# A change to a kernel

A Trainium2 kernel in raw Bass. Each change is traced through the code before it is run; then its result is given, and at the end why.

## The inputs

From the reference program:

~~~python
D_MODEL = 1024
BATCH = 1
SEQ = 256
DEPTH = 1
HEAD_DIM = 64
SB_HEADS = 8
MB_HEADS = 8
SB_WIDTH = SB_HEADS * HEAD_DIM
MB_WIDTH = MB_HEADS * HEAD_DIM
SB_QBLOCK = 128
MB_BLOCK = 256
MB_TOPK = 3
MB_QCHUNK = 64
REL_BUCKETS = 32
REL_MAX_DIST = 128
IN_WIDTH = 3 * SB_WIDTH + 3 * MB_WIDTH + 2 * D_MODEL
N_EXPERTS = 64
N_GROUPS = 8
TOPK_GROUPS = 4
TOPK_EXPERTS = 8
EXPERT_FF = 256
SHARED_FF = 256
ROUTED_SCALE = 2.5
MOE_ROW_BLOCK = 256
N_MOD = 6
EPS = 1e-6
NEG = -1e30
D_CONV = D_MODEL
CONV_WIDTH = 3
MLA_HEADS = 8
QK_NOPE = 128
QK_ROPE = 64
V_HEAD = 128
Q_LORA = 256
KV_LORA = 128
ROPE_THETA = 10000.0
Q_BLOCK = 128
MEM_LEN = 256
MEM_HEADS = 4
MEM_HEAD_DIM = D_MODEL // MEM_HEADS
N_EXPERTS_2 = 16
EXPERT_FF_2 = 1024
CAPACITY_FACTOR = 2
IN_COLS = 3 * D_CONV + Q_LORA + KV_LORA + QK_ROPE + 2 * D_MODEL
_drawn_inputs = setup_inputs
def setup_inputs(seed=0):
    out = dict(first_inputs(seed))
    for name, value in second_inputs(seed + 1).items():
        if name != "x":
            out[name + "_2"] = value
    return out
def setup_inputs(seed=0):
    import zlib
    import numpy as np
    out = dict(_drawn_inputs(seed))
    spreads = {}
    factors = {'norm_mix_g_2': 2.917,
     'conv_b_2': 4.249,
     'q_norm_g_2': 8.0,
     'kv_norm_g_2': 8.0,
     'b_gate_2': 8.0,
     'norm_mem_g_2': 8.0,
     'norm_memkv_g_2': 8.0,
     'norm_moe_g_2': 10.209,
     'norm_final_g_2': 8.031}
    for name, (base, spread) in spreads.items():
        noise = np.random.default_rng([zlib.crc32(name.encode()), seed]).standard_normal(out[name].shape)
        drawn = base * np.exp(spread * noise) if base else spread * noise
        out[name] = __import__('jax').numpy.asarray(drawn.astype(out[name].dtype))
    for name, factor in factors.items():
        out[name] = (out[name] * factor).astype(out[name].dtype)
    return out
~~~

## The kernel

This version passes the check below. Parts that the changes do not touch are left out, as marked.

~~~python
import math
from contextlib import ExitStack
import numpy as np
import concourse.bass as bass
from concourse import mybir
F32 = mybir.dt.float32
F32R = mybir.dt.float32r
I32 = mybir.dt.int32
ALU = mybir.AluOpType
ACT = mybir.ActivationFunctionType
AX = mybir.AxisListType.X
P = 128
D = 1024
KT = D // P
# ... lines 15 to 25 left out
PLANNED = 68
EXTRA = T * TOPK // 32
# ... lines 28 to 32 left out
PIECE_AT = {_p: _u for _u, _p in enumerate((10, 11, 13, 14, 16, 17, 19, 20))}
# ... lines 34 to 39 left out
E2, FF2, CAP2 = 16, 1024, 32
# ... lines 41 to 44 left out
RING, SLOT = 6, 4096
# ... lines 46 to 49 left out
for _name, _rows in (("c", 8), ("b_ada", 48), ("norm1_g", 8), ("norm2_g", 8), ("final_g", 8), ("norm_mix_g_2", 8),
                     ("norm_mem_g_2", 8), ("norm_memkv_g_2", 8), ("norm_moe_g_2", 8), ("norm_final_g_2", 8)):
    VEC[_name] = (sum(n for _, n in VEC.values()), _rows)
VEC2 = {}
for _name, _rows in (("b_gate_2", 16), ("conv_w_2", 24), ("conv_b_2", 8), ("q_norm_g_2", 2), ("kv_norm_g_2", 1),
                     ("rel_bias", 8)):
    VEC2[_name] = (sum(n for _, n in VEC2.values()), _rows)
# ... lines 57 to 65 left out
    before = (r[:, None] < r[None, :]).astype(np.float32)
# ... lines 67 to 75 left out
    half = MLA_ROPE // 2
# ... lines 77 to 109 left out
ADA_ORDER = (0, 2, 1, 3) + tuple(range(ADA_FIRST, ADA))
# ... lines 111 to 129 left out
SLOT_A, NA = slots_of(CHUNKS_A, 0)
# ... lines 131 to 133 left out
SPLIT = [("a", n) for n, c in enumerate(CHUNKS_A) if c[0] not in WHOLE] + \
        [("b", n) for n, c in enumerate(CHUNKS_B) if c[0] not in WHOLE]
SPLIT_AT = {x: k for k, x in enumerate(SPLIT)}
# ... lines 137 to 164 left out
for _name in JOBS + JOBS2:
    if _name in PLACED:
        AT[_name] = (PLACED[_name], sum(b == PLACED[_name] for b, _ in AT.values()))
# ... lines 168 to 170 left out
    AT[_name] = (_next % BANKS, sum(b == _next % BANKS for b, _ in AT.values()))
# ... lines 172 to 175 left out
def build(nc, a, out):
    ctx = ExitStack()
    with ctx:
# ... lines 179 to 183 left out
        sb("ring_place", [P, RING * SLOT + 8])
        ring_place += -ring_place % 32
        ring = nc.alloc_sbuf_tensor_at("ring", [P, RING, SLOT], F32, offset=ring_place)
        ring_r = nc.alloc_sbuf_tensor_at("ring_r", [P, RING, SLOT], F32R, offset=ring_place)
        NBUF, BUF = 13, KT * T
        sb("arena_place", [P, NBUF * BUF])
        place = nc.sbuf_base - NBUF * BUF * 4
        arena = nc.alloc_sbuf_tensor_at("arena", [P, NBUF * BUF], F32, offset=place)
        arena_r = nc.alloc_sbuf_tensor_at("arena_r", [P, NBUF * BUF], F32R, offset=place)
# ... lines 193 to 199 left out
        psum = ctx.enter_context(nc.psum_tensor("psum", [P, 8, 512], F32))
        bias_table = nc.dram_tensor("bias_table", (HEADS, PAD), F32, kind="Internal").ap()
        def buf(i, n=BUF, off=0):
            return arena[:, i * BUF + off:i * BUF + off + n]
        def buf_r(i, n=BUF, off=0):
            return arena_r[:, i * BUF + off:i * BUF + off + n]
# ... lines 206 to 208 left out
        before = cst[:, C_BEFORE:C_BEFORE + P]
        after = cst[:, C_AFTER:C_AFTER + P]
# ... lines 211 to 263 left out
        xg = buf(3, KT * P).rearrange("p (k c) -> p k c", k=KT)
# ... lines 265 to 269 left out
        sil2 = buf(4, 256, 1024)
# ... lines 271 to 295 left out
        aT2 = [buf(3, 256, 1024 + 256 * e).rearrange("p (k c) -> p k c", c=CAP2) for e in range(4)]
# ... lines 297 to 305 left out
        PART_AT = {x: i for i, x in enumerate(PARTS)}
# ... lines 307 to 361 left out
        p2_ready, gathered2, g2_copied, pwT2_done, pwT2_copied, gu2_copied, turned2, sil2_ready, aT2_ready, y20_copied, y21_copied, scattered2 = (
# ... lines 363 to 374 left out
        def where(chunk_id):
            part, n = chunk_id
            chunks, at, base, loads = (CHUNKS_A, SLOT_A, 0, load_a) if part == "a" else (CHUNKS_B, SLOT_B, NA, load_b)
            s = at[n] % RING
            return s, loads[s], 16 * sum(pieces(chunks[m]) for m in range(n + 1) if at[m] % RING == s)
        def pieces(spec):
            return 2 if spec[:3] == ("w_in_2", 3072, 512) else 1
        added = [buf(11, SLOT), buf(9, SLOT)]
        ORDER2 = (0, 1, "first added", "second added", 2, 3, 4, 5)
        once = buf(5, SLOT)
        parted = (buf(8), buf(1))
        LAST_ROWS = 22
        ONCE, PARTED = RING2, RING2 + 1
        def slot2(c, first):
            if first and c == ONCE:
                return once, load_once, 0
            if first and c == PARTED:
                return None, load_parted, 0
            j = ORDER2[(c - 2 * (not first or c > PARTED)) % RING2]
            if j == "first added":
                return added[0], load_x[0], 0
            if j == "second added":
# ... lines 397 to 407 stand in the diff
            return ring[:, s, c], ring_r[:, s, c], ring_r[:, (s + 1) % RING, c]
        @block.sync
        def _(sp):
            def load(ap, spec, done):
                name, c0, cols, k = spec
                if spec[:3] == ("w_in_2", 3072, 512):
                    dst = ap.rearrange("p (k c) -> p k c", k=k)
                    src = a[name][0].rearrange("(k p) c -> p k c", p=P)
                    sp.dma_start(dst[:, :, 0:448], src[:, :, 3072:3520]).then_inc(done, 16)
                    sp.dma_start(dst[:, :, 448:512], src[:, :, 3456:3520]).then_inc(done, 16)
                elif name == "shared_gate":
                    dst = ap[:, 0:KT * FF1].rearrange("p (k f) -> p k f", k=KT)
                    sp.dma_start(dst, a["w_gate_sh"][0].rearrange("(k p) f -> p k f", p=P)).then_inc(done, 16)
                elif spec == CHUNKS_A[IN_A[0]]:
                    dst = ap.rearrange("p (k c) -> p k c", k=k)
                    for h, landed in enumerate((first_in, done)):
                        sp.dma_start(dst[:, 4 * h:4 * h + 4, :], a[name][0, 512 * h:512 * h + 512, 0:cols].rearrange("(k p) c -> p k c", p=P))\
                          .then_inc(landed, 16)
                else:
                    sp.dma_start(ap[:, 0:k * cols].rearrange("p (k c) -> p k c", k=k),
                                 a[name][0, :, c0:c0 + cols].rearrange("(k p) c -> p k c", p=P)).then_inc(done, 16)
            sp.dma_start(vec[:, :], a["vectors"]).then_inc(vec_in, 16)
            sp.dma_start(xT, a["x_columns"].rearrange("p (k t) -> p k t", t=T)).then_inc(x_in, 16)
            for n, spec in enumerate(CHUNKS_A):
# ... lines 432 to 436 left out
            def memory_weights(c, halves=()):
                if c:
                    sp.wait_ge(kv_made, 2 * c)
                for h in range(2) if c else halves:
                    src = a["w_mem_kv_2"][0, 512 * h:512 * h + 512, 512 * c:512 * c + 512]
                    sp.dma_start(kv_w[c][h], src.rearrange("(k p) c -> p k c", p=P))\
# ... lines 443 to 454 left out
            def gate_or_up(m, w, e0, e1, i=0):
# ... lines 456 to 459 left out
                dst = ring[:, (NA + c) % RING, :].rearrange("p (e k) -> p e k", e=2)
                for j, e in enumerate((e0, e1)):
                    sp.dma_start(dst[:, j], a[w][0, e].rearrange("(p k) f -> p (k f)", p=P)).then_inc(done, 16)
            def down(m, e0, e1, i=0):
# ... lines 464 to 467 left out
                dst = ring[:, (NA + c) % RING, :].rearrange("p (e k) -> p e k", e=2)
                for j, e in enumerate((e0, e1)):
                    sp.dma_start(dst[:, j], a["w_down_e"][0, e].rearrange("(p k) f -> p (k f)", p=P)).then_inc(done, 16)
# ... lines 471 to 474 left out
            def quad(m, e, i=0):
                for g, w in enumerate(("w_gate_e", "w_up_e")):
# ... lines 477 to 480 left out
            def experts(col, n):
                at = lambda j: slice(col + j, col + j + 1) if isinstance(col, int) else bass.ds(col + j, 1)
# ... lines 483 to 488 left out
            sp.wait_ge(table_ready, 1)
            for j in range(4):
                pair(6 + 3 * j, [sp.value_load(tab_i[0:1, 4 + 2 * j + h:5 + 2 * j + h], min_val=0, max_val=E1 - 1) for h in range(2)])
            memory_weights(0, (1,))
            for i in range(ROUNDS1):
                es = experts(i * 8 + 12, 8)
                pair(18 + i * 12, es[0:2])
                pair(21 + i * 12, es[2:4])
                quad(24 + i * 12, es[4:8])
            extra = sp.value_load(tab_i[0:1, PLANNED + EXTRA:PLANNED + EXTRA + 1], min_val=0, max_val=EXTRA // 4)
            turns = sp.snap(extra + 1)
            with sp.Fori(0, turns) as i:
                quad(STEADY, experts(i * 4 + (PLANNED - 4), 4), i * 6)
            for n, spec in enumerate(CHUNKS_B):
                m = SLOT_B[n] - NA
                if m < RING:
                    sp.wait_ge(used_a, turns * 6 + (NU + STEADY + m - RING + 1))
                else:
                    sp.wait_ge(used_b, m - RING + 1)
                load(ring[:, SLOT_B[n] % RING, :], spec, load_b[SLOT_B[n] % RING])
# ... lines 509 to 518 stand in the diff
                    if c < LAST_ROWS:
                        dst = place.rearrange("p (e k) -> p e k", e=2)
                        for j in range(2):
                            sp.dma_start(dst[:, j], rows(2 * (c % 2) + j).rearrange("(p k) f -> p (k f)", k=2)).then_inc(landed, 16)
                    else:
                        dst = place.rearrange("p (e f) -> p e f", e=4)
                        for j in range(4):
                            sp.dma_start(dst[:, j], rows(j).rearrange("(p k) f -> p k f", k=2)[:, c % 2]).then_inc(landed, 16)
            for c in range(24):
                if c == ONCE:
                    full(sp, "mla3")
                elif c == PARTED:
                    full(sp, "gN3")
                elif c > PARTED:
                    sp.wait_ge(used_b, NB + c - RING2 - 1 + 2 * (c > 2 * RING2 + 1))
                elif ORDER2[c] in ("first added", "second added"):
                    full(sp, "mO3")
                else:
                    sp.wait_ge(used_b, NB + ORDER2[c] - RING + 1)
                expert2(c, 0, True)
            with sp.Fori(0, TURNS2 - 1) as i:
                for c in range(24):
                    sp.wait_ge(used_b, i * 24 + (NB + 24 + c - RING2 + 1))
                    expert2(c, i, False)
            for j in range(4):
                t, half = j // 2, slice(512 * (j % 2), 512 * (j % 2) + 512)
                evacuated(sp, f"oN{j}")
                sp.dma_start(out[0, t * P:(t + 1) * P, half], oN[:, t, half]).then_inc(out_done, 16)
            sp.wait_ge(out_done, 64)
        def arrived(eng, chunk_id):
            _, done, value = where(chunk_id)
            eng.wait_ge(done, value)
        def arrived_moe1(eng, m, i=None):
            s = (NA + m) % RING
            base = sum(pieces(CHUNKS_A[n]) for n in range(len(CHUNKS_A)) if SLOT_A[n] % RING == s)
            count = 16 * (base + sum(DMAS[m % RING:m + 1:RING]))
# ... lines 555 to 562 stand in the diff
                eng.wait_ge(landed, 16 * (base + same(True, c + 1)))
        @block.gpsimd
        def _(pool):
            pool.dma_start(onehot[0:32, :], a["buckets"]).then_inc(tables_in, 16)
            pool.dma_start(rbias[:, :], a["router_bias"][0:1, :].to_broadcast([P, E1])).then_inc(tables_in, 16)
            pool.wait_ge(bias_staged, 2)
            pool.dma_start(bias_table, bias_st).then_inc(bias_out, 16)
            pool.wait_ge(bias_out, 16)
            arrived(pool, ("a", IN_A[0]))
            for p in range(P):
                pool.dma_start(biasT[p:p + 1], bias_table[:, P - 1 - p:P - 1 - p + T].unsqueeze(0)).then_inc(bias_in, 16)
            evacuated(pool, "in9_1")
            pool.dma_start(xT, a["x_columns"].rearrange("p (k t) -> p k t", t=T)).then_inc(again_in, 16)
            pool.wait_ge(at_exp, HEADS)
            pool.dma_start(wr1, a["w_router"][0].rearrange("(k p) e -> p k e", p=P)).then_inc(wr1_in, 16)
            full(pool, f"av{PAIRS - 1}")
            pool.dma_start(order, a["order"]).then_inc(order_in, 16)
            pool.wait_ge(scattered, 4)
            pool.dma_start(rope, a["rope"]).then_inc(rope_in, 16)
            pool.wait_ge(x_low, 4 * PART_AT["yn"] + 4)
            evacuated(pool, "mix0")
            pool.dma_start(wr2, a["w_router_2"][0].rearrange("(k p) e -> p k e", p=P)).then_inc(wr2_in, 16)
        @block.scalar
        def _(act):
            A = nc.scalar.activation
            def copy_out(name, dst, src=None):
                src = full(act, name) if src is None else src
                frees(A(dst, src, ACT.Copy), name)
# ... lines 591 to 610 left out
            def x_high_part(name, half):
                for q in (4 * half, 4 * half + 2):
                    k = slice(q, q + 2)
# ... lines 614 to 616 left out
            A(csil, vcols("c"), ACT.Silu).then_inc(csil_ready, 1)
# ... lines 618 to 713 left out
            for j in range(4):
# ... lines 715 to 718 left out
                dst = hN_hi[:, t, :].rearrange("p (k c) -> p c k", k=KT)[:, 64 * half:64 * half + 64, :]
                A(dst, full(act, nm).rearrange("p (c k) -> p c k", k=KT), ACT.Copy).then_inc(hn_high, 1)
            frees(A(shg_s, full(act, "shg").rearrange("p (k t) -> p k t", t=T), ACT.Silu), "shg")
# ... lines 722 to 725 left out
            def moe1_pass(p, m, gu, j, i3=0, i12=0, late=0):
# ... lines 727 to 732 left out
                A(sil1, psum[:, 6, 0:256], ACT.Silu).then_inc(sil_ready, 1)
# ... lines 734 to 738 left out
                if u is not None:
# ... lines 740 to 764 left out
            def squares_of_x(j, done, dst=sq[1]):
                A(dst[:, 2 * j:2 * j + 2, :], xT[:, 2 * j:2 * j + 2, :], ACT.Square).then_inc(done, 1)
# ... lines 767 to 831 left out
            for i, g in enumerate((g_conv, g_mla)):
# ... lines 833 to 878 left out
            copy_out("mP3", at_pT[1])
            memory_high(2)
            memory_high(3)
            for j in range(4):
                act.wait_ge(u6_ready, j + 1)
                squares_of_x(j, mo_squares, sq[0])
            row_rstd_act(1)
            act.wait_ge(at_max, 2 * HEADS + MEMH + 1)
            for t in range(TT):
                ins = A(rt2[:, t, :], bank("route2")[:, t * E2:(t + 1) * E2], ACT.Exp, bias=mx2[:, 0, t:t + 1],
                        scale=row_rstd[:, t:t + 1], accum_out=sm2[:, 0, t:t + 1])
            frees(ins, "route2")
            for j in range(4):
                nm = f"gN{j}"
                t, half = j // 2, j % 2
                dst = hN[:, t, :].rearrange("p (k c) -> p c k", k=KT)[:, 64 * half:64 * half + 64, :]
                frees(A(dst, full(act, nm).rearrange("p (c k) -> p c k", k=KT), ACT.Copy, scale=row_rstd[:, t:t + 1]), nm)
            act.sem_inc(y20_copied, 1)
            with act.Fori(0, TURNS2) as i:
                for e in range(4):
                    act.wait_ge(used_b, i * 24 + (NB + 4 * e + 4))
# ... lines 900 to 907 stand in the diff
            for j in range(4):
                act.wait_ge(acc_read, 5 + j)
                A(sq[1][:, 2 * j:2 * j + 2, :], xT[:, 2 * j:2 * j + 2, :], ACT.Square).then_inc(act_squares, 1)
                if j < 2:
                    ins = A(hT[:, j, :], xT[:, j, :], ACT.Copy, scale=vcol("norm_final_g_2", j))
            ins.then_inc(gained, 1)
            act.wait_ge(row_mean, 3)
            A(rstd_col, rstd_col, ACT.Sqrt).then_inc(row_step, 1)
            act.wait_ge(row_ready, 3)
            for j in (1, 3):
                frees(A(oN[:, j // 2, 512:D], full(act, f"oN{j}"), ACT.Copy, scale=rstd_col[:, j // 2:j // 2 + 1]), f"oN{j}")
        @block.vector
        def _(dve):
            V = nc.vector
            steps = [0]
            def step(ins):
                ins.then_inc(dve_step, 1)
                steps[0] += 1
                return steps[0]
            def after_step(n=None):
                dve.wait_ge(dve_step, steps[0] if n is None else n)
# ... lines 929 to 935 left out
            def x_low_part(name, half):
                hi, lo = PARTS[name]
                for q in (4 * half, 4 * half + 2):
                    k = slice(q, q + 2)
# ... lines 940 to 946 left out
            def squares(src, sqb, j, gain_sq=None):
                if gain_sq is None:
                    k = slice(2 * j, 2 * j + 2)
                    V.tensor_tensor(sqb[:, k, :], src[:, k, :], src[:, k, :], ALU.mult).then_inc(squares_ready, 1)
                    return
                for k in (2 * j, 2 * j + 1):
                    ins = V.scalar_tensor_tensor(sqb[:, k, :], src[:, k, :], gain_sq[:, k:k + 1], src[:, k, :], ALU.mult, ALU.mult)
# ... lines 954 to 960 left out
            def scaled(n, dst, src, gain):
                dve.wait_ge(rstd_ready, n + 1)
                for k in range(KT):
                    ins = V.scalar_tensor_tensor(dst[:, k, :], src[:, k, :], gain(k), rstd_of(n), ALU.mult, ALU.mult)
# ... lines 965 to 979 left out
            for j in range(4):
                k = slice(2 * j, 2 * j + 2)
                step(V.tensor_tensor(hT[:, k, :], xT[:, k, :], rstd_of(1).unsqueeze(1).to_broadcast([P, 2, T]), ALU.mult))
            NF = 4 * ADA_FIRST
            for half in range(2):
# ... lines 985 to 988 left out
                h = slice(4 * half, 4 * half + 4)
# ... lines 990 to 1168 left out
            for t in range(TT):
                e = slice(t * E1, (t + 1) * E1)
# ... lines 1171 to 1176 left out
            for t in range(TT):
                e = slice(t * E1, (t + 1) * E1)
# ... lines 1179 to 1187 left out
            def item_part(w, nm):
                ps = full(dve, nm)[:, 0:TT * (PLANNED + EXTRA)].rearrange("p (t s) -> p t s", t=TT)
                dst = items[:, w, :, 0:PLANNED + EXTRA]
                frees(V.tensor_scalar(dst, ps, -FAR, None, ALU.add) if w == 0 else V.tensor_copy(dst, ps), nm)
# ... lines 1192 to 1196 left out
            def onehots(parts):
                for col0, kind, c0 in parts:
# ... lines 1199 to 1219 left out
            E = slice(0, E1)
# ... lines 1221 to 1284 left out
            def gather_copy(n, width, c0, count):
                dve.wait_ge(gathered, count)
                b = psum[:, 4 + 3 * (n % 2), :]
                if width == T:
                    dst, src = xg1[:, 2 * n:2 * n + 2, c0:c0 + T], b.rearrange("p (k c) -> p k c", k=2)
                else:
                    dst, src = xg1[:, n, c0:c0 + width], b[:, 0:width]
                V.tensor_copy(dst, src).then_inc(g_copied, 1)
# ... lines 1293 to 1296 left out
            def moe1_pass(p, j, i3=0, copies=None, turn=None):
# ... lines 1298 to 1312 left out
                if turn is not None:
# ... lines 1314 to 1358 left out
            def add_accumulated(j, gate):
                if gate is None:
# ... lines 1361 to 1363 left out
                for m in (2 * j, 2 * j + 1):
                    ps = psum[:, m // 2, (m % 2) * T:(m % 2) * T + T]
                    if gate is None:
# ... lines 1367 to 1370 left out
            def gained_pair(src, gain, j, done):
                for k in (2 * j, 2 * j + 1):
                    ins = V.tensor_scalar(hT[:, k, :], src[:, k, :], gain(k), None, ALU.mult)
                ins.then_inc(done, 1)
            def low_pair(name, j):
                hi, lo = PARTS[name]
                k = slice(2 * j, 2 * j + 2)
# ... lines 1378 to 1408 left out
            def scaled_out(name, dst, by):
                ps = full(dve, name).rearrange("p (k t) -> p k t", t=T)
                frees(V.tensor_tensor(dst, ps, by.unsqueeze(1).to_broadcast([P, 2, T]), ALU.mult), name)
# ... lines 1412 to 1438 left out
            for j in range(3):
                ps = full(dve, f"rot{j}")
                ms = (4 + 2 * j, 5 + 2 * j) if j < 2 else (3,)
                for n, m in enumerate(ms):
# ... lines 1443 to 1447 left out
                for n, m in enumerate(ms):
# ... lines 1449 to 1451 left out
            def softmax_max(name, h, scale=None):
# ... lines 1453 to 1455 left out
                if scale is None:
# ... lines 1457 to 1567 left out
            for h in range(MEMH):
                ps = full(dve, f"mO{h}").rearrange("p (k t) -> p k t", t=T)
                dve.wait_ge(x_high, 4 * PART_AT["mo"] + h + 1)
                k = slice(2 * h, 2 * h + 2)
# ... lines 1572 to 1597 left out
            for r in range(CAP2 // 8):
# ... lines 1599 to 1606 left out
            dve.sem_inc(route_ready, 1)
            step(V.tensor_tensor(items[:, 1, :, 0:E2], rt2, sel2.rearrange("p (t e) -> p t e", t=TT), ALU.mult))
            ps = full(dve, "rank2")
            frees(V.scalar_tensor_tensor(rk[:, 0:TT * E2], ps[:, 0:TT * E2], FAR, sel2, ALU.add, ALU.mult), "rank2")
            evacuated(dve, "rank2")
            after_step()
            step(V.tensor_scalar(items[:, 0, :, 0:E2], rk[:, 0:TT * E2].rearrange("p (t e) -> p t e", t=TT), -FAR, None, ALU.add))
            after_step()
            for ahead in (g2_copied, aT2_ready, y21_copied):
                dve.sem_inc(ahead, 1)
            with dve.Fori(0, TURNS2) as i:
                dve.wait_ge(pwT2_done, i + 1)
                for t in range(TT):
                    for j in range(4):
                        c = slice(CAP2 * j, CAP2 * (j + 1))
                        ins = V.tensor_scalar(Pg[:, t, c], iota[:, 0:CAP2], items[:, 0, t, bass.ds(i * 4 + j, 1)], None, ALU.is_equal)
                ins.then_inc(p2_ready, 1)
                for t in range(TT):
                    for j in range(4):
                        r = items[:, 0, t, bass.ds(i * 4 + j, 1)]
                        w = items[:, 1, t, bass.ds(i * 4 + j, 1)]
                        c = slice(CAP2 * j, CAP2 * (j + 1))
                        ins = V.tensor_scalar(Pw[:, t, c], iota[:, 0:CAP2], r, w, ALU.is_equal, ALU.mult)
                ins.then_inc(pw2_ready, 1)
                for q in range(4):
                    dve.wait_ge(gathered2, i * 4 + (q + 1))
                    b = psum[:, 4, 256 * (q % 2):256 * (q % 2) + 256]
                    V.tensor_copy(xg[:, 2 * q:2 * q + 2, :], b.rearrange("p (k c) -> p k c", k=2)).then_inc(g2_copied, 1)
                dve.wait_ge(pwT2_done, i + 2)
# ... lines 1636 to 1644 stand in the diff
                V.tensor_copy(y_s[:, 512:D], psum[:, 7, :]).then_inc(y21_copied, 1)
            for j in range(4):
                add_accumulated(j, None)
            dve.wait_ge(acc_read, 8)
            for k in range(2, KT):
                ins = V.tensor_scalar(hT[:, k, :], xT[:, k, :], vcol("norm_final_g_2", k), None, ALU.mult)
            ins.then_inc(dve_gained, 1)
            frees(V.tensor_copy(rstd_of(7), full(dve, "ms7")[:, 0:T]), "ms7")
            frees(V.tensor_scalar(rstd_col, full(dve, "row7")[:, 0:TT], 1.0 / D, EPS, ALU.mult, ALU.add), "row7")
            evacuated(dve, "row7")
            dve.sem_inc(row_mean, 1)
            dve.wait_ge(row_step, 3)
            V.reciprocal(rstd_col, rstd_col).then_inc(row_ready, 1)
            dve.wait_ge(row_ready, 3)
            for j in (0, 2):
                ps = full(dve, f"oN{j}")
                frees(V.tensor_scalar(oN[:, j // 2, 0:512], ps, rstd_col[:, j // 2:j // 2 + 1], None, ALU.mult), f"oN{j}")
        @block.tensor
        def _(pe):
            mm = nc.tensor.matmul
            turn = nc.tensor.transpose
# ... lines 1666 to 1674 left out
            def product(ps_of, w, x, arriving=None, gives=None):
# ... lines 1676 to 1678 left out
                for k in range(nk):
                    if (k0 + k) % 2 == 0:
                        pe.wait_ge(x_low, 4 * PART_AT[name] + (k0 + k) // 2 + 1)
                        if arriving is not None:
                            pe.wait_ge(w_low, 4 * arriving + k // 2 + 1)
                    for i, (a_, b_) in enumerate(((w[0], hi), (w[0], lo), (w[1], hi))):
                        ins = ps_of(a_, b_, k, k == 0 and i == 0, k == nk - 1 and i == 2)
                        if gives is not None and k == 0 and i == 0:
                            ins.then_inc(*gives)
                return ins
            def project(name, w, x, m, arriving=None, gives=None):
                ps = start(name)
                for t in range(2):
                    c = slice((m + t) * P, (m + t + 1) * P)
                    ins = product(lambda a_, b_, k, first, last: mm(ps[:, t * T:(t + 1) * T], a_[:, k, c], b_[:, k, :],
                                                                    start=first, stop=last), w, x, None if t else arriving,
                                  None if t else gives)
                done(ins, name)
            def half_project(ps, w, x, m, t):
                c = slice(m * P, (m + 1) * P)
                return product(lambda a_, b_, k, first, last: mm(ps[:, t * T:(t + 1) * T], a_[:, k, c], b_[:, k, :],
                                                                 start=first, stop=last, skip_group_check=True), w, x)
            def project_rows(name, w, x, t, arriving=None, gives=None):
                ps = start(name)
                done(product(lambda a_, b_, k, first, last: mm(ps, b_[:, k, t * P:(t + 1) * P], a_[:, k, :],
                                                               start=first, stop=last), w, x, arriving, gives), name)
            def project_whole(name, w, src, m):
                ps = start(name)
                nk = w.shape[1]
                for t in range(2):
                    for k in range(nk):
                        ins = mm(ps[:, t * T:(t + 1) * T], w[:, k, (m + t) * P:(m + t + 1) * P], src[:, k, :],
# ... lines 1711 to 1748 left out
            def columns(n, place=None, rows=None, gives=None):
                evacuated(pe, f"ada{n}")
                place = psum[:, 7, 4 * ADA_ORDER[n]:4 * ADA_ORDER[n] + 4] if place is None else place
                rows = ada_rows[n % 2] if rows is None else rows
                for b in range(4):
                    ins = mm(place[:, b:b + 1], rows[:, b * P:(b + 1) * P], sel_col, start=True, stop=True)
                    if gives is not None and b == 0:
                        ins.then_inc(*gives)
                return ins
            def modulation(n, place, gives=None):
                w = chunk_a(place, 512)
# ... lines 1760 to 1762 left out
                for k in range(2):
                    for q in range(4):
                        ins = mm(ps[32 * q:32 * q + 32, :], cs32[:, 2 * q + k, :], w[:, 2 * q + k, :],
                                 start=(k == 0), stop=(k == 1))
                        if gives is not None and k == 0 and q == 0:
# ... lines 1768 to 1779 left out
            def norm_total(name, part):
                evacuated(pe, f"ms{name}")
                done(mm(start(f"sum{name}")[:, 0:T], ones, part, start=True, stop=True), f"sum{name}")
# ... lines 1783 to 1792 left out
            def project_by_halves(w):
                hi, lo = PARTS["h1"]
                for half in range(2):
                    for j in range(2):
                        name = f"in0_{j}"
                        ps = bank(name) if half else start(name)
                        for t in range(2):
                            c = slice((2 * j + t) * P, (2 * j + t + 1) * P)
                            for k in range(4 * half, 4 * half + 4):
# ... lines 1802 to 1804 left out
                                for i, (a_, b_) in enumerate(((w[0], hi), (w[0], lo), (w[1], hi))):
# ... lines 1806 to 1810 left out
            for c in range(6):
# ... lines 1812 to 1830 left out
                for i, n in enumerate(ADA_BEHIND.get(c, ())):
# ... lines 1832 to 1839 left out
            def attend(p):
# ... lines 1841 to 1843 left out
                for b, pr in ((0, sc_a), (1, sc_pT)):
                    o = b * T
                    for t in range(TT):
                        for i in range(2):
                            v = V1[:, t, b * 512 + (2 * p + i) * HD:b * 512 + (2 * p + i + 1) * HD]
                            src, dst = (pr[:, i, 0:T], (o, o + T)) if t == 0 else (pr[:, i, T:W3], (o + P, o + T))
                            ins = mm(ps[64 * i:64 * i + 64, dst[0]:dst[1]], v, src, start=(t == 0), stop=(t == 1), skip_group_check=True)
                done(ins, f"av{p}")
            halves = (slice(0, 64), slice(64, 128))
            for p in range(PAIRS):
                start(f"zz{p}")
                q, k = [QK[r, p, :] for r in halves], [QK[r, 4 + p, :] for r in halves]
# ... lines 1856 to 1863 left out
                q, k = [QK[r, 8 + p, :] for r in halves], [QK[r, 12 + p, :] for r in halves]
# ... lines 1865 to 1893 left out
            def branch(name, w, k0, m, ks, arriving=None, gives=None):
                hi, lo = (part[:, k0:k0 + 4, :] for part in PARTS["O"])
                ps = start(name) if ks[0] == 0 else bank(name)
                for t in range(2):
                    c = slice((m + t) * P, (m + t + 1) * P)
                    for k in ks:
                        if t == 0 and arriving is not None:
                            pe.wait_ge(w_low, 4 * arriving + k + 1)
                        evacuated(pe, f"av{k}")
                        for i, (a_, b_) in enumerate(((w[0], hi), (w[0], lo), (w[1], hi))):
                            ins = mm(ps[:, t * T:(t + 1) * T], a_[:, k, c], b_[:, k, :], start=(t == 0 and k == 0 and i == 0),
                                     stop=(k == 3 and i == 2), skip_group_check=True)
                            if gives is not None and t == 0 and k == ks[0] and i == 0:
# ... lines 1907 to 1944 left out
            def logits(name, parts, n, col):
                evacuated(pe, parts)
# ... lines 1947 to 1950 left out
            def whole_piece(ps, w, src, piece):
                t, half = piece // 2, piece % 2
                for k in range(4 * half, 4 * half + 4):
                    ins = mm(ps[:, t * T:(t + 1) * T], w[:, k, t * P:(t + 1) * P], src[:, k, :], start=(k == 0), stop=(k == KT - 1))
# ... lines 1955 to 1988 left out
            for i, src in enumerate((rk, wts)):
                for t in range(TT):
                    ins = turn(ps[0:64, i * T + t * P:i * T + (t + 1) * P], src[:, t * E1:(t + 1) * E1], ident)
# ... lines 1992 to 2015 left out
            def scatter1(j, m0, m1, opens=False):
                for m in range(m0, m1):
                    for y in (y_hi, y_lo):
                        ins = mm(acc(m), y[:, m * P:(m + 1) * P], PT1[j], start=(opens and m % 2 == 0 and y is y_hi), stop=False,
                                 skip_group_check=True)
                return ins
            def gather1(n, width, c0):
                nk = 2 if width == T else 1
                for k in range(nk):
                    for t in range(TT):
                        for h in (hN_hi, hN_lo):
                            kk = nk * n + k
                            ins = mm(psum[:, 4 + 3 * (n % 2), k * width:(k + 1) * width], h[:, t, kk * P:(kk + 1) * P],
                                     Pg1[:, t, c0:c0 + width], start=(t == 0 and h is hN_hi), stop=(t == TT - 1 and h is hN_lo))
# ... lines 2030 to 2055 left out
            def moe1_pass(p, m, j, kind, prev, i3=0, turn_i=None, copied=None, nxt=None, turned_next=None, late=0):
# ... lines 2057 to 2061 left out
                width = 64 if kind is FULL else 32
# ... lines 2063 to 2065 left out
                if copied is not None:
# ... lines 2067 to 2071 left out
                for g in range(2):
# ... lines 2073 to 2077 left out
                    for k in range(KT):
                        if p == 0 and g == 0 and k % 2 == 0:
                            pe.wait_ge(g_copied, k // 2 + 1)
                        for b, e in enumerate(blocks):
                            c = slice(width * b, width * (b + 1))
# ... lines 2083 to 2085 left out
                if prev is not None:
                    pe.wait_ge(y_copied, i3 + p)
                def gu_turns():
                    pe.wait_ge(gu_copied, i3 + (p + 1))
                    pe.wait_ge(pT_copied, i3 + (p + 1))
                    for b in range(4):
                        src = gu_s[:, 256 * (b // 2) + b % 2:256 * (b // 2) + 256:2]
                        ins = turn(psum[:, 6, b * P:(b + 1) * P], src, ident)
                    ins.then_inc(turned, 1)
                if nxt is None:
                    if prev is not None:
                        scatter1(prev, 0, 4)
                    gu_turns()
                    if prev is not None:
# ... lines 2100 to 2118 left out
                if u is not None:
# ... lines 2120 to 2130 left out
                for half in range(2):
                    if nxt is not None:
                        pe.wait_ge(g_copied, count + (steps - 1 + half))
                    for k in range(2):
                        for b, e in enumerate(blocks):
# ... lines 2136 to 2142 left out
                if turned_next is not None:
# ... lines 2144 to 2160 left out
            for i in range(ROUNDS1):
                last = 12 + KT
                moe1_pass(6, 18 + i * 12, 0, FULL, 2, i * 3, copied=i * KT + last, turned_next=1)
# ... lines 2164 to 2166 left out
                else:
                    moe1_pass(8, 24 + i * 12, 2, QUAD, 1, i * 3, nxt=(i + 5, KT, XW, 0, i * KT + last), turned_next=0)
# ... lines 2169 to 2171 left out
            with pe.Fori(0, turns1) as i:
                last = 12 + KT * ROUNDS1
# ... lines 2174 to 2177 left out
                pe.wait_ge(g_copied, i * 4 + last)
                for q in range(4):
                    if q >= 2:
                        pe.wait_ge(g_copied, i * 4 + (last + q - 1))
                    gather1(q, T, P)
                moe1_pass(PASSES1, STEADY, 2, QUAD, None, i, i, copied=i * 4 + (last + 4), late=1)
# ... lines 2184 to 2190 left out
            for q in range(4):
                pe.wait_ge(x_low, 4 * PART_AT["h4"] + q + 1)
                pe.wait_ge(w_low, 4 * SPLIT_AT[("b", 0)] + q + 1)
                for n, name in enumerate(("cq", "ckv")):
                    for t in range(2):
                        c = slice((2 * n + t) * P, (2 * n + t + 1) * P)
                        for k in (2 * q, 2 * q + 1):
                            for i, (a_, b_) in enumerate(((w[0], hi), (w[0], lo), (w[1], hi))):
# ... lines 2199 to 2258 left out
            for j in range(3):
# ... lines 2260 to 2262 left out
                for n, m in enumerate((4 + 2 * j, 5 + 2 * j) if j < 2 else (3,)):
# ... lines 2264 to 2273 left out
            def latent_scores(p):
                pair = (2 * p, 2 * p + 1)
                ps = [start(f"ls{s}") for s in pair]
                for i, s in enumerate(pair):
# ... lines 2278 to 2280 left out
                for t in range(TT):
                    for i, s in enumerate(pair):
                        r = slice(64 * i, 64 * i + 64)
# ... lines 2284 to 2287 left out
            def latent_turn(h, gives=None):
                pe.wait_ge(at_p_ready, HEADS + h + 1)
                ps = start(f"lp{h}")
                for k in range(TT):
                    for t in range(TT):
                        if gives is not None and k == 0 and t == 1:
# ... lines 2294 to 2296 left out
            def latent_out(h, gives=None):
                ps = start(f"lo{h}")
                evacuated(pe, f"lp{h}")
                for k in range(TT):
                    if gives is not None and k == 1:
# ... lines 2302 to 2348 left out
            def memory_turn(h, gives=None):
                pe.wait_ge(at_p_ready, 2 * HEADS + h + 1)
                ps = start(f"mP{h}")
                for k in range(TT):
                    for t in range(TT):
                        if gives is not None and k == 0 and t == 1:
# ... lines 2355 to 2365 left out
            def memory_project(j, w, heads, gives=None):
                hi, lo = PARTS["mo"]
                ps = start(f"mo{j}") if heads[0] == 0 else bank(f"mo{j}")
                for t in range(2):
                    c = slice((2 * (j % 2) + t) * P, (2 * (j % 2) + t + 1) * P)
                    for k in range(2 * heads[0], 2 * heads[-1] + 2):
                        evacuated(pe, f"mO{k // 2}")
                        for i, (a_, b_) in enumerate(((w[0], hi), (w[0], lo), (w[1], hi))):
                            ins = mm(ps[:, t * T:(t + 1) * T], a_[:, k, c], b_[:, k, :], start=(t == 0 and k == 0 and i == 0),
                                     stop=(k == KT - 1 and i == 2), skip_group_check=True)
                            if gives is not None and t == 0 and k == 2 * heads[0] and i == 0:
# ... lines 2377 to 2435 left out
                    ins = mm(ps[:, t:t + 1], partial6[:, t * P:(t + 1) * P], sel_col, start=True, stop=True)
                done(ins, "row6")
                logits("route2", "logit2", E2, C_SUM2)
            rows_of_h("gN", second_route)
            pe.wait_ge(route_ready, 6)
            ps = start("affT")
            for t in range(TT):
                ins = turn(ps[0:E2, t * P:(t + 1) * P], rt2[:, t, :], ident)
            done(ins, "affT")
            pe.wait_ge(route_ready, 7)
            ps = start("selT")
            for t in range(TT):
                ins = turn(ps[:, t * E2:(t + 1) * E2], rt[0:E2, 512 + t * P:512 + (t + 1) * P], ident[0:E2, 0:E2])
            done(ins, "selT")
            pe.wait_ge(route_ready, 8)
            ps = start("rank2")
            mm(ps[:, 0:E2], before, sel2[:, 0:E2], start=True, stop=True)
            mm(ps[:, E2:2 * E2], ones, sel2[:, 0:E2], start=True, stop=False)
            done(mm(ps[:, E2:2 * E2], before, sel2[:, E2:2 * E2], start=False, stop=True), "rank2")
            for nm in last_uses(opened):
                evacuated(pe, nm)
            for nm in ("gN0", "gN1", "gN2", "gN3"):
                evacuated(pe, nm)
            def gather(q, done_sem):
                for kk in (2 * q, 2 * q + 1):
                    for t in range(TT):
                        ins = mm(psum[:, 4, kk % 4 * P:(kk % 4 + 1) * P], hN[:, t, kk * P:(kk + 1) * P], Pg[:, t, :],
                                 start=(t == 0), stop=(t == TT - 1))
                ins.then_inc(done_sem, 1)
            def weights_turn(done_sem):
                for t in range(TT):
                    ins = turn(psum[:, 6, t * P:(t + 1) * P], Pw[:, t, :], ident)
                ins.then_inc(done_sem, 1)
            def scatter(m0, wT, opens):
                for m in range(m0, m0 + 4):
                    ins = mm(acc(m), y_s[:, m * P:(m + 1) * P], wT, start=(opens and m % 2 == 0), stop=False, skip_group_check=True)
                    if m % 2:
                        ins.then_inc(scattered2, 1)
            pe.sem_inc(pwT2_done, 1)
            pe.sem_inc(scattered2, 4)
            def moe2_turn(i, n):
                pe.wait_ge(p2_ready, i + (n + 1))
                pe.wait_ge(g2_copied, i * 4 + (4 * n + 1))
                gather(0, gathered2)
                pe.wait_ge(pw2_ready, i + (n + 1))
                weights_turn(pwT2_done)
                for e in range(4):
                    b = 5 + 2 * (e % 2)
                    if e == 0:
# ... lines 2485 to 2502 stand in the diff
                        pe.wait_ge(pwT2_copied, i + (n + 1))
                    else:
                        pe.wait_ge(aT2_ready, i * 4 + (4 * n + e + 1))
                    for f in range(4):
                        src = gu2_s[:, 2 * P * (f // 2) + f % 2:2 * P * (f // 2) + 2 * P:2]
                        ins = turn(psum[:, 6, f * P:(f + 1) * P], src, ident)
                    ins.then_inc(turned2, 1)
                pe.wait_ge(aT2_ready, i * 4 + (4 * n + 5))
                def down_products(k, w):
                    for half in range(2):
                        for e in range(4):
                            ins = mm(psum[32 * e:32 * e + 32, 5 + 2 * half, :], aT2[e][:, k, :],
                                     w(e)[:, half * 512:(half + 1) * 512], start=(k == 0), stop=(k == KT - 1))
                        if half == 0 and k == KT - 1:
                            ins.then_inc(y20_done, 1)
                    return ins
                for c in range(16, LAST_ROWS, 2):
                    arrived_moe2(pe, i, c, n)
                    arrived_moe2(pe, i, c + 1, n)
                    pair = [slot2(c + x, not n)[0].rearrange("p (e k f) -> p e k f", e=2, k=2) for x in range(2)]
                    down_products(c - 16, lambda e: pair[e // 2][:, e % 2, 0])
                    down_products(c - 15, lambda e: pair[e // 2][:, e % 2, 1]).then_inc(used_b, 2)
                for c in range(LAST_ROWS, 24):
                    arrived_moe2(pe, i, c, n)
                    w = slot2(c, not n)[0].rearrange("p (e f) -> p e f", e=4)
# ... lines 2528 to 2586 left out
~~~

## The check

Each version is built for the chip and then run in the instruction-level simulator with its race detector on. The run must end, and the outputs must be finite and agree with the reference within bounds. A version can fail by a data race, a semaphore race, a deadlock, NaN or inf, wrong values, a read of memory that it has not written, or a refusal by the build. The simulator fills memory that was never written with NaN and refuses most reads of bytes that still belong to an earlier tile. The race detector takes semaphore waits and drains, with what follows from them, as order. Queue order serves between TensorE's matmuls and transposes, except in the row-tile case below; on another engine it does not order a compute instruction's write after an earlier compute instruction's read, whatever the distance. It also counts as data races, when nothing orders them, two engines on one PSUM bank and 32-partition quadrant, reads included; two matmuls from different row tiles of one tiling mode into one bank and quadrant; and two Pool instructions in which different Q7 cores both read or both write the same 16 partitions, the cores being counted from each operand's start partition. A wait on an engine's compute instruction covers its earlier compute instructions. Most reads of SBUF or PSUM bytes last written under another tensor's name are refused, padding included.

## Change 1, to the kernel above

~~~diff
--- before.py
+++ after.py
@@ -397,11 +397,18 @@
                 return added[1], load_x[1], 0
             s = (NA + NB + j) % RING
             return ring[:, s, :], load_b[s], sum(pieces(CHUNKS_B[m]) for m in range(len(CHUNKS_B)) if SLOT_B[m] % RING == s)
-        def gate_and_up(c, first):
+        def four_rows(c, first):
             if first and c == PARTED:
-                return parted
-            place = slot2(c, first)[0].rearrange("p (g k) -> p g k", g=2)
-            return place[:, 0], place[:, 1]
+                halves = parted
+            else:
+                place = slot2(c, first)[0].rearrange("p (h k) -> p h k", h=2)
+                halves = (place[:, 0], place[:, 1])
+            halves = [h.rearrange("p (k f) -> p k f", k=2) for h in halves]
+            return [halves[k // 2][:, k % 2, :] for k in range(4)]
+        def parts(c, first):
+            if c >= 16:
+                return 2 if c < LAST_ROWS else 4
+            return 2 if first and c == PARTED else 1
         def split_views(k, q):
             s = where(SPLIT[k])[0]
             c = slice(q * SLOT // 4, (q + 1) * SLOT // 4)
@@ -509,10 +516,14 @@
             def expert2(c, i, first):
                 place, landed, _ = slot2(c, first)
                 if c < 16:
-                    dst = gate_and_up(c, first)
-                    for g, w in enumerate(("w_exp_gate_2", "w_exp_up_2")):
-                        src = a[w][0, i * 4 + (c // 4 + 4 * (not first))].rearrange("(p k) f -> p (k f)", p=P)
-                        sp.dma_start(dst[g], src[:, (c % 4) * 2 * FF2:((c % 4) + 1) * 2 * FF2]).then_inc(landed, 16)
+                    w = "w_exp_gate_2" if c % 4 < 2 else "w_exp_up_2"
+                    src = a[w][0, i * 4 + (c // 4 + 4 * (not first))].rearrange("(p k) f -> p (k f)", p=P)
+                    f0 = c % 2 * SLOT
+                    if place is None:
+                        for h in range(2):
+                            sp.dma_start(parted[h], src[:, f0 + h * BUF:f0 + (h + 1) * BUF]).then_inc(landed, 16)
+                    else:
+                        sp.dma_start(place, src[:, f0:f0 + SLOT]).then_inc(landed, 16)
                 else:
                     f0 = (c - 16) // 2 * 2 * P
                     rows = lambda j: a["w_exp_down_2"][0, i * 4 + (j + 4 * (not first)), f0:f0 + 2 * P, :]
@@ -555,8 +566,7 @@
             eng.wait_ge(load_a[s], count if i is None else i * (16 * DMAS[m]) + count)
         def arrived_moe2(eng, i, c, n=0):
             _, landed, base = slot2(c, not n)
-            parts = [2] * LAST_ROWS + [4] * (24 - LAST_ROWS)
-            same = lambda first, last: sum(parts[m] for m in range(last) if slot2(m, first)[1] is landed)
+            same = lambda first, last: sum(parts(m, first) for m in range(last) if slot2(m, first)[1] is landed)
             if n:
                 eng.wait_ge(landed, i * (16 * same(False, 24)) + 16 * (base + same(True, 24) + same(False, c + 1)))
             else:
@@ -900,8 +910,7 @@
                     A(gu2_s, psum[:, 5 + 2 * (e % 2), :], ACT.Copy).then_inc(gu2_copied, 1)
                     act.wait_ge(turned2, i * 4 + (e + 1))
                     act.wait_ge(aT2_ready, i * 4 + (e + 1))
-                    A(sil2.rearrange("p (f c) -> p f c", c=64),
-                      psum[:, 6, :].rearrange("p (f c) -> p f c", c=P)[:, :, 0:64], ACT.Silu).then_inc(sil2_ready, 1)
+                    A(sil2, psum[:, 6, 0:256], ACT.Silu).then_inc(sil2_ready, 1)
                 act.wait_ge(y20_done, i + 1)
                 act.wait_ge(scattered2, i * 4 + 4)
                 A(y_s[:, 0:512], psum[:, 5, :], ACT.Copy).then_inc(y20_copied, 1)
@@ -1636,9 +1645,9 @@
                 V.tensor_copy(PwT, psum[:, 6, 0:T]).then_inc(pwT2_copied, 1)
                 for e in range(4):
                     dve.wait_ge(sil2_ready, i * 4 + (e + 1))
-                    V.tensor_tensor(aT2[e].rearrange("p (h f) c -> p f h c", h=2),
-                                    sil2.rearrange("p (f h c) -> p f h c", f=4, h=2),
-                                    psum[:, 6, :].rearrange("p (f g h c) -> p f g h c", f=4, g=2, h=2)[:, :, 1], ALU.mult)\
+                    V.tensor_tensor(aT2[e].rearrange("p (q r) c -> p r q c", r=2),
+                                    sil2.rearrange("p (r q c) -> p r q c", r=2, q=4),
+                                    psum[:, 6, 256:512].rearrange("p (r q c) -> p r q c", r=2, q=4), ALU.mult)\
                      .then_inc(aT2_ready, 1)
                 dve.wait_ge(used_b, i * 24 + (NB + 24))
                 dve.wait_ge(scattered2, i * 4 + 4)
@@ -2485,18 +2494,23 @@
                         pe.wait_ge(y20_copied, i + (n + 1))
                     if e == 1:
                         pe.wait_ge(y21_copied, i + (n + 1))
+                    if e == 0:
+                        for q in range(1, 4):
+                            if q > 1:
+                                pe.wait_ge(g2_copied, i * 4 + (4 * n + q))
+                            gather(q, gathered2)
+                        pe.wait_ge(g2_copied, i * 4 + (4 * n + 3))
                     for c in range(4 * e, 4 * e + 4):
-                        if e == 0:
-                            if c:
-                                gather(c, gathered2)
-                            pe.wait_ge(g2_copied, i * 4 + (4 * n + c + 2))
+                        if c == 1:
+                            pe.wait_ge(g2_copied, i * 4 + (4 * n + 5))
                         arrived_moe2(pe, i, c, n)
-                        w = [half.rearrange("p (k f) -> p k f", k=2) for half in gate_and_up(c, not n)]
-                        for k in range(2):
+                        w = four_rows(c, not n)
+                        g = slice(256 * (c % 4 // 2), 256 * (c % 4 // 2) + 256)
+                        for k in range(4):
+                            kk = 4 * (c % 2) + k
                             for q in range(4):
-                                kk = 2 * (c % 4) + k
-                                ins = mm(psum[32 * q:32 * q + 32, b, :], xg[:, kk, CAP2 * e:CAP2 * (e + 1)],
-                                         w[q // 2][:, k, (q % 2) * 512:(q % 2 + 1) * 512], start=(kk == 0), stop=(kk == KT - 1))
+                                ins = mm(psum[32 * q:32 * q + 32, b, g], xg[:, kk, CAP2 * e:CAP2 * (e + 1)],
+                                         w[k][:, 256 * q:256 * (q + 1)], start=(kk == 0), stop=(kk == KT - 1))
                         ins.then_inc(used_b, 1)
                     pe.wait_ge(gu2_copied, i * 4 + (4 * n + e + 1))
                     if e == 0:
~~~

### Trace

1. The hunks, in order.
   - `four_rows` replaces `gate_and_up`: a chunk becomes four rows of 1024. `parts(c, first)` gives the number of DMAs per chunk.
   - `expert2`: chunks with c < 16 now hold only gate or only up, 4096 columns, one DMA (two for PARTED).
   - `arrived_moe2`: counts through `parts`.
   - Scalar: Silu of `psum[:, 6, 0:256]` into `sil2`.
   - Vector: new views for `aT2[e]`, `sil2` and bank 6 columns 256:512.
   - Tensor: gathers 1..3 move ahead of chunk 0, with new `g2_copied` waits. Products go to `psum[32q:32q+32, b, g]` with 256 columns each.

2. Does the load agree with its reader? For c=0, `c % 4 < 2` selects gate and `f0 = 0`, so rows k=0..3 of each partition are loaded. For c=1, f0=4096 gives rows 4..7. c=2 and c=3 repeat this for up. The reader uses `kk = 4 * (c % 2) + k` with `w[k]`, and `four_rows` returns row k at `halves[k // 2][:, k % 2, :]`. For c=1, k=3 this is offset 3072 of the slot, row 7, and kk=7. These match.

3. The parted chunk: slot2 names it PARTED, place is None, and `parted` is buf(8) and buf(1), BUF = 2048 columns each. The DMAs take `f0 + h * BUF`, two rows per half, as `four_rows` expects. `load_parted` gets 32 and the wait is 16*(0 + 2) = 32. This count closes.

4. Other counts: each whole chunk below 16 adds 16 and `parts` says 1; chunks 16..21 add 32 (`for j in range(2)`); 22 and 23 add 64 (`range(4)`). In the later turns `parts(c, False)` gives 1 for c=9, where place is a normal slot, so one DMA is issued. First-turn and loop totals agree with `same(True, 24)` and `same(False, c + 1)`.

5. Does the up group destroy the gate result in the same bank? Gate ends with stop at kk=7 in c%4=1, in columns 0:256. Up starts at kk=0 in c%4=2, in columns 256:512, quadrant by quadrant. The Trainium skill's PSUM page says that the first matmul's flag clears bits over bank and quadrant, not data. Gate is complete by then, so nothing more accumulates onto it. Its values survive.

6. Layout after the transpose: partition 32q+c of `gu2_s` holds features 256q+j, gate at column j and up at 256+j. `src` for f=0,1 takes j=2m+r of gate, so bank 6 columns 0:256 are (r q c); f=2,3 put up at 256:512. The vector write goes to k = 2q+r, feature 256q+2m+r. The down load takes rows 256*((c-16)//2) onwards as `(p k)` with k=2, and `down_products(c - 16, ...)` uses k=2q and then 2q+1. The features match. The views have three free dims, both sides are [P, 2, 4, 32], and only one vector input is in PSUM.

7. Gather waits, turn t = i + n. One `g2_copied` is added ahead, and copy q brings it to 4t+q+2. `gather(q)` writes `psum[:, 4, kk % 4 * P ...]`: q=0 columns 0:256, q=1 columns 256:512, q=2 columns 0:256, q=3 columns 256:512. All are bank 4 and all four quadrants. The vector side waits `gathered2` at 4t+q+1, then copies `psum[:, 4, 256 * (q % 2):...]`.

8. Before the change: c=0 waited for 4t+2, then c=1 issued `gather(1)`. Copy 0 had therefore ended before gather 1 wrote the bank; likewise for 2 and 3.

9. Now, with t=0: `gather(0, gathered2)` raises `gathered2` to 1 and copy 0 may start reading bank 4. The tensor queue goes on: `pe.wait_ge(pw2_ready, 1)`, `weights_turn`, `pe.wait_ge(y20_copied, 1)`, then q=1. `if q > 1` skips the wait, so `gather(1)` writes bank 4 columns 256:512. Does either earlier wait cover copy 0? `pw2_ready` is raised by the vector Pw instruction, which precedes copy 0 in program order. `y20_copied` >= 1 is met by `act.sem_inc(y20_copied, 1)` before the scalar loop. Neither follows from copy 0.

10. So copy 0 (vector read, bank 4, all quadrants) and gather 1 (tensor write, same bank and quadrants) have no order. Disjoint columns do not help: the skill's PSUM page says a different address in the same bank and quadrant still collides, and the check counts this pair.

11. The next pair: q=2 waits for 4t+2, which is copy 0 only. Copy 1 reads columns 256:512 (it raises the semaphore to 4t+3) while gather 2 writes columns 0:256. This is a second unordered pair, and q=3 waiting for 4t+3 leaves copy 2 beside gather 3. Byte overlap itself is guarded: gather 2 overwrites only what copy 0 read. The values would therefore be right.

12. Reads of `xg`: chunk 0 needs kk 0..3, written by copies 0 and 1, and the wait for 4t+3 covers them. Chunk 1 needs kk 4..7, and `if c == 1` waits for 4t+5, which is copy 3. Later experts follow on the same queue. These close.

13. Is there a hang? Copy 3 needs gather 3, which needs only copy 1. Every chain advances, and sync's `used_b` count remains one per chunk below 16. No cycle appears.

14. Weighing: loads, counts, layouts and accumulation groups agree. The fault is in the gather section: the wait between copy 0 and gather 1 went with the old chunk loop, and the new waits guard columns rather than the bank. The missing order exists in every turn, starting at the first, whatever the timing. The forecast is a data race on PSUM bank 4 between the vector copy and the next gather.

Verdict before the run: it fails with a data race (chance of passing: 3 in 100).

### Result

The version failed with a data race.

~~~text
PsumBankConflict: PSUM bank conflict (core 0): DVE READ(psum) and the earlier PE WRITE(psum) both use PSUM bank 4, partitions 0-31, and nothing orders them: the earlier instruction is PE instruction #6307 and engine DVE is only synchronized with PE instructions through #6301.
Prior Instruction I-12702 :  PE Matmult out=[dt.float32@psum_set+2432:[[4096, 128], [1, 128]]] in=[dt.float32@arena_51_set+9600:[[26624, 128], [1, 128]], dt.float32@arena_51_set+5504:[[26624, 128], [1, 128]]] start_tensor_calc=False stop_tensor_calc=True tile_size=(128, 128) tile_position=(0, 0)  update:S[gathered_moe2]++1
Current Instruction I-4848 : DVE TensorCopy wait:S[gathered_moe2]>=R[DVE_tmp_4743] out=[dt.float32@arena_51_set+6144:[[26624, 128], [1, 256]]] in=[dt.float32@psum_set+2048:[[4096, 128], [1, 256]]]  update:S[gather_copied_moe2]++1
~~~

## Trying a fix

Steps 9 and 10 found it: the DVE read at +2048 into arena +6144 is copy 0; PE #6307 at +2432 ends gather 1, while #6301 ends gather 0. Step 11 names the same slip at gathers 2 and 3. Each gather must wait for the copy just before it.

~~~diff
--- before.py
+++ after.py
@@ -2497,8 +2497,6 @@
                     if e == 0:
                         for q in range(1, 4):
-                            if q > 1:
-                                pe.wait_ge(g2_copied, i * 4 + (4 * n + q))
+                            pe.wait_ge(g2_copied, i * 4 + (4 * n + q + 1))
                             gather(q, gathered2)
-                        pe.wait_ge(g2_copied, i * 4 + (4 * n + 3))
                     for c in range(4 * e, 4 * e + 4):
                         if c == 1:
~~~

With one count ahead, copy q-1 ends at 4t+q+1, so each gather now follows the previous read of bank 4. Gather 3's wait for 4t+4 also covers the removed wait for 4t+3 before chunk 0. No cycle arises, since each copy needs only its own, already issued gather. The remaining risk is a fault that the early stop hid, in the new loads, layouts or left-out tail; the trace's counts for these hold, so passing is likely. Chance of passing: 90 in 100.

The patched version passed the check.

The run confirms the order that the patch adds; it was not run on a chip. The patch cures the fault: all three later gathers now follow the previous read of bank 4, and they still stand ahead of chunk 0. Given up is the overlap of a gather with the copy before it, and chunk 0's products now also follow copy 2, though they need only copies 0 and 1. The code shows no other place to mend.

## Why change 1 failed

The rule that different columns of one bank and quadrant still collide comes from the check's text and the Trainium skill's PSUM page. Before change 1, the wait at c=0 for 4t+2 stood ahead of gather 1, and the waits at c=1 and c=2 did the same for gathers 2 and 3. A chip would be harmed if the accesses overlapped: the page reports a collision error and mostly wrong data for the reader.

The trace in hindsight. The forecast was right, and step 9 decided it: "`if q > 1` skips the wait, so `gather(1)` writes bank 4".

Step 11 holds one false statement: "The values would therefore be right." Ordering the bytes does not protect a colliding read; the PSUM page says such readers mostly get wrong data. Its two further pairs, copy 1 with gather 2 and copy 2 with gather 3, are real by the code but not shown by the message. The patched version orders both.

That step 4's c=9 is PARTED rests on `RING2`, whose defining line is left out; the eight entries of `ORDER2` make it likely. The count of 1 in later turns does not rest on it, since `parts(c, False)` gives 1 for every c below 16. The passing run supports the layouts and counts of steps 2 to 6 in the simulator.

To carry over. When waits are regrouped around PSUM writes that alternate between column halves of one bank, check that each write is ordered after every earlier read by another engine from any columns of that bank and quadrant, not only after the read of the columns it overwrites.
